# A change to a kernel

A Trainium2 kernel in raw Bass for eight cores. Each change is traced through the code before it is run; then its result is given, and at the end why.

## The inputs

From the reference program:

~~~python
D_MODEL = 1024
BATCH = 1
SEQ = 2048
DEPTH = 1
N_MIXERS = 3
D_FF = 4 * D_MODEL
RMS_EPS = 1e-6
NEG_INF = -1e30
NUM_BUCKETS = 32
REL_MAX_DISTANCE = 2048
DA_HEAD_DIM = 64
DA_HEADS = D_MODEL // (2 * DA_HEAD_DIM)
DA_Q_BLOCK = 128
LRU_WIDTH = D_MODEL
LRU_BLOCK_WIDTH = 256
LRU_BLOCKS = LRU_WIDTH // LRU_BLOCK_WIDTH
CONV_WIDTH = 4
LRU_C = 8.0
DIL_HEAD_DIM = 64
DIL_HEADS = D_MODEL // DIL_HEAD_DIM
DIL_PATTERNS = ((128, 1), (512, 4), (2048, 16))
DIL_GROUPS = len(DIL_PATTERNS)
BAND_BLOCK = 128
N_BIAS_COLS = 2 * DA_HEADS
kernel_name = 'hybrid_diffattn_rglru_dilated_adaln'
_drawn_inputs = setup_inputs
def setup_inputs(seed: int = 0) -> dict:
    key = jax.random.key(seed)
    ks = iter(jax.random.split(key, 40))
    n_a = len(range(0, DEPTH, N_MIXERS))
    n_b = len(range(1, DEPTH, N_MIXERS))
    n_c = len(range(2, DEPTH, N_MIXERS))
    D, W = D_MODEL, LRU_WIDTH
    def nrm(shape, scale):
        return jax.random.normal(next(ks), shape, jnp.float32) * scale
    def gain(shape):
        return 1.0 + nrm(shape, 0.05)
    inp = {}
    inp['x'] = nrm((BATCH, SEQ, D), 1.0)
    inp['c'] = nrm((BATCH, D), 1.0)
    inp['rel_bias'] = nrm((NUM_BUCKETS, N_BIAS_COLS), 0.5)
    inp['w_ada'] = nrm((DEPTH, D, 6 * D), 0.5 * D ** -0.5)
    inp['b_ada'] = nrm((DEPTH, 6 * D), 0.02)
    inp['norm_mix'] = gain((DEPTH, D))
    inp['norm_mlp'] = gain((DEPTH, D))
    inp['mlp_w1'] = nrm((DEPTH, D, D_FF), D ** -0.5)
    inp['mlp_w2'] = nrm((DEPTH, D_FF, D), D_FF ** -0.5)
    inp['da_w_qkv'] = nrm((n_a, D, 3 * D), D ** -0.5)
    inp['da_w_o'] = nrm((n_a, D, D), D ** -0.5)
    inp['da_q_gain'] = gain((n_a, DA_HEAD_DIM))
    inp['da_k_gain'] = gain((n_a, DA_HEAD_DIM))
    inp['da_lam_q1'] = nrm((n_a, DA_HEAD_DIM), 0.1)
    inp['da_lam_k1'] = nrm((n_a, DA_HEAD_DIM), 0.1)
    inp['da_lam_q2'] = nrm((n_a, DA_HEAD_DIM), 0.1)
    inp['da_lam_k2'] = nrm((n_a, DA_HEAD_DIM), 0.1)
    inp['da_sub_gain'] = gain((n_a, 2 * DA_HEAD_DIM))
    inp['lru_w_in'] = nrm((n_b, D, 2 * W), D ** -0.5)
    inp['lru_conv_w'] = nrm((n_b, CONV_WIDTH, W), CONV_WIDTH ** -0.5)
    inp['lru_conv_b'] = nrm((n_b, W), 0.02)
    inp['lru_w_x'] = nrm((n_b, LRU_BLOCKS, LRU_BLOCK_WIDTH, LRU_BLOCK_WIDTH), LRU_BLOCK_WIDTH ** -0.5)
    inp['lru_b_x'] = nrm((n_b, W), 0.02)
    inp['lru_w_a'] = nrm((n_b, LRU_BLOCKS, LRU_BLOCK_WIDTH, LRU_BLOCK_WIDTH), LRU_BLOCK_WIDTH ** -0.5)
    inp['lru_b_a'] = nrm((n_b, W), 0.02)
    a_c = jax.random.uniform(next(ks), (n_b, W), jnp.float32, minval=0.9, maxval=0.999)
    a0 = a_c ** (1.0 / LRU_C)
    inp['lru_a_param'] = jnp.log(a0) - jnp.log1p(-a0)
    inp['lru_w_out'] = nrm((n_b, W, D), W ** -0.5)
    inp['dil_w_qkv'] = nrm((n_c, D, DIL_GROUPS * 3 * D), D ** -0.5)
    inp['dil_w_o'] = nrm((n_c, D, D), D ** -0.5)
    inp['dil_q_gain'] = gain((n_c, DIL_HEAD_DIM))
    inp['dil_k_gain'] = gain((n_c, DIL_HEAD_DIM))
    return inp
def setup_inputs(seed=0):
    import zlib
    import numpy as np
    out = dict(_drawn_inputs(seed))
    spreads = {}
    factors = {'norm_mix': 8.0,
     'da_q_gain': 8.0,
     'da_k_gain': 8.0,
     'da_lam_q1': 8.0,
     'da_lam_k1': 28.46,
     'da_lam_q2': 8.0,
     'da_lam_k2': 8.0,
     'da_sub_gain': 4.732,
     'norm_mlp': 3.26}
    for name, (base, spread) in spreads.items():
        noise = np.random.default_rng([zlib.crc32(name.encode()), seed]).standard_normal(out[name].shape)
        drawn = base * np.exp(spread * noise) if base else spread * noise
        out[name] = __import__('jax').numpy.asarray(drawn.astype(out[name].dtype))
    for name, factor in factors.items():
        out[name] = (out[name] * factor).astype(out[name].dtype)
    return out
~~~

## The kernel

This version passes the check below. Parts that the changes do not touch are left out, as marked.

~~~python
import itertools
import math
from contextlib import ExitStack
import concourse.bass as bass
import numpy as np
from concourse import mybir
F32 = mybir.dt.float32
F32R = mybir.dt.float32r
ALU = mybir.AluOpType
ACT = mybir.ActivationFunctionType
CORES = 8
P = 128
D = 1024
S = 2048
F = 4 * D
DB = D // P
HD = 64
HEADS = D // (2 * HD)
BANK = 512
OWN = S // CORES
# ... lines 21 to 24 left out
BUCKETS = 32
REL_MAX = 2048
MASK = 1e30
DIAG = CORES * (P - 1) + S + CORES
# ... lines 29 to 32 left out
FB = FC // P
LAMBDA = 8 * DB + 3
VECTORS = LAMBDA + 4
def f32(ap):
    return ap.bitcast(F32)
# ... lines 38 to 47 left out
class Scratch:
    def __init__(self, nc):
        def dram(name, shape):
            return nc.dram_tensor(name, shape, F32, kind="Internal").ap()
        self.gates = dram("gates", (2, D))
        self.bias_row = dram("bias_row", (2 * HEADS, DIAG))
# ... lines 54 to 56 left out
class Persist:
    def __init__(self, nc, ctx):
        def sb(name, shape, dt=F32):
            return ctx.enter_context(nc.sbuf_tensor(name, shape, dt))
        self.ident = sb("ident", [P, P])
# ... lines 62 to 66 left out
        self.mod = sb("mod", [P, 6 * DB])
        self.affine = sb("affine", [P, 2, DB])
        self.c_silu = sb("c_silu", [P, DB])
        self.neg_lambda = sb("neg_lambda", [P, 1])
        self.columns = sb("columns", [P, VECTORS])
        self.b_ada = self.columns[:, 0:6 * DB]
        self.norm_gain = self.columns[:, 6 * DB:8 * DB].rearrange("p (n b) -> p n b", b=DB)
        self.q_gain, self.k_gain, self.sub_gain = (self.columns[:, n:n + 1] for n in range(8 * DB, LAMBDA))
class Shared:
    def __init__(self, nc, ctx, ahead):
        def sem(name):
            return ctx.enter_context(nc.semaphore(name))
# ... lines 79 to 95 left out
        self.wo_in = [sem(f"wo_in{h}") for h in range(HEADS)]
    def in_turn(self, ctx, *uses):
        tensors = []
        for n, use in enumerate(uses):
            with ExitStack() as earlier:
                of = ctx if n == len(uses) - 1 else earlier
# ... lines 102 to 148 left out
def projection_units():
    units, normed = [], 0
    for chunk, (kind, half) in enumerate((("v", 0), ("k", 0), ("k", 1), ("q", 0), ("q", 1), ("v", 1))):
        tiles = TILES if kind == "q" else S // P
        for t in range(tiles):
            units.append(Unit(len(units), normed, chunk, kind, half * (BANK // P), t, t == 0, t == tiles - 1))
            normed += kind != "v"
    return units
def keep_busy(nc, keep, ps, n):
    for _ in range(n):
        nc.tensor.matmul(ps, keep.ones[:], keep.ident[:], start=True, stop=True)
def project(nc, ins, keep, scr, shared):
    GT = BANK
    GN = GT // P
    GROUPS = S // GT
    HB = DB // 2
# ... lines 165 to 170 stand in the diff
    LJ = LATE_N // P
    PARTS = 4
    RAW = DB // 2
    ROWS = -(-DIAG // BANK)
    MAPS = BANK // HD
    COLUMN = {"k": D, "q": 0, "v": 2 * D}
    PEND = 7
    SPREAD_AFTER = 8
# ... lines 179 to 184 stand in the diff
    HAND_ON = units[-8].n
    TOKENS = S // P
    lasts = [u.n for u in units if u.last]
# ... lines 188 to 190 left out
    LATE_AT |= {n: (1 + k // 2, k % 2 * HB, k % 2 * HB + HB) for k, n in enumerate(halves[:2 * (LATES - 1)])}
    LATE_SUM_AFTER = {n + (2 if n < TOKENS else 1): m for n, (m, start, stop) in LATE_AT.items() if stop == DB}
    LATE_LOAD_AT = {max(n - 2, TOKENS - 3): [] for n in LATE_AT}
    for n, (m, start, stop) in LATE_AT.items():
        if start == 0:
            LATE_LOAD_AT[max(n - 2, TOKENS - 3)].append(m)
# ... lines 197 to 200 left out
    with ExitStack() as ctx:
        def sb(name, shape, dt=F32, of=ctx):
            return of.enter_context(nc.sbuf_tensor(name, shape, dt))
        def pb(name, shape):
            return ctx.enter_context(nc.psum_tensor(name, shape, F32))
        def sem(name):
            return ctx.enter_context(nc.semaphore(name))
        with ExitStack() as first_use:
            sb("h_hi_front", [P, DB, HALF], of=first_use)
            row = sb("row", [2 * HEADS, DIAG], of=first_use)
# ... lines 211 to 219 stand in the diff
        with ExitStack() as second_use:
            whole_low = sb("squares_lo", [P, TILES, DB, HALF], of=second_use)
        with ExitStack() as first_use:
            sb("h_lo_front", [P, DB, HALF], of=first_use)
            ada = sb("ada_early", [P, ADA_BUFS, HB, BANK], of=first_use)
# ... lines 225 to 239 left out
        ps_t = [pb(f"ps_q{i}", [P, BANK]) for i in range(2)]
        ps_b = pb("ps_b", [P, BANK])
        ps_mod = pb("ps_mod", [P, 6 * DB])
        ps_vec = ps[2]
        c_in = sem("c_in")
        rel_in = sem("rel_in")
        small_in = sem("small_in")
        hot_in = sem("hot_in")
        ada_in = [sem(f"ada_in{i}") for i in range(ADA_BUFS)]
# ... lines 249 to 253 left out
        row_out = sem("row_out")
        const_ok = sem("const_ok")
        ident_ok = sem("ident_ok")
# ... lines 257 to 267 stand in the diff
        xsq_ok = sem("xsq_ok")
        xsum_ok = sem("xsum_ok")
        own_ok = sem("own_ok")
# ... lines 271 to 285 left out
        ss_ok = sem("ss_ok")
        sd_ok = sem("sd_ok")
        rs_ok = sem("rs_ok")
# ... lines 289 to 295 stand in the diff
        early_acc = (acc[:].rearrange("p h n -> p (h n)"), kn[:])
        def columns(chunk):
            u = next(u for u in units if u.chunk == chunk)
            return slice(COLUMN[u.kind] + u.head * P, COLUMN[u.kind] + u.head * P + BANK)
# ... lines 300 to 336 left out
                          ).then_inc((x_next_in if g >= 2 else x_in)[half], 16)
        with nc.Block() as block:
            @block.sync
# ... lines 340 to 347 stand in the diff
                def store(u):
                    tokens = slice(u.tile * P, (u.tile + 1) * P)
                    heads = slice(u.head, u.head + BANK // P)
                    if u.kind == "v":
                        sp.wait_ge(whole_ok, u.n + 1)
                        to = scr.v[heads, :, u.tile].rearrange("h p e -> p h e")
                    else:
                        sp.wait_ge(qk_ok, u.of_kind + 1)
                        to = (scr.k if u.kind == "k" else scr.q)[heads, :, tokens].rearrange("h p s -> p h s")
# ... lines 357 to 361 left out
                    sp.dma_start(to, output_of(u).rearrange("p (h e) -> p h e", e=P)).then_inc(done_out[u.n % 2], 16)
                def hand_on():
                    for i in range(2):
                        sp.wait_ge(done_out[i], 16 * (LAST_V // 2))
                    sp.wait_ge(mod_mm, EARLY + LATES)
                    shared.load_q(sp, scr, 0)
                    sp.wait_ge(w_lo_ok, W_CHUNKS * DB)
# ... lines 369 to 375 stand in the diff
                    shared.load_k(sp, scr, 1)
                    for half in range(2):
                        shared.load_v(sp, scr, 0, half)
                    shared.load_bias(sp, scr, 1)
                with nc.allow_non_contiguous_dma(reason="a column of a small vector"):
                    sp.dma_start(ccol[:, 0, :], ins["c"][0].rearrange("(b p) -> p b", p=P)).then_inc(c_in, 16)
                for half in range(2):
# ... lines 383 to 385 left out
                    for d in range(half * RAW, (half + 1) * RAW):
                        sp.dma_start(raw(d), w_v[:, d, columns(0)]).then_inc(w_in[d // 2], 16)
                for half in range(2):
                    load_x(sp, 1, half)
                for n in range(ADA_BUFS, 2 * EARLY):
                    load_ada(n)
                for u in units:
                    if u.n >= 2:
                        store(units[u.n - 2])
                    if u.n == HAND_ON:
                        hand_on()
                        sp.wait_ge(exp_a, 3)
                        for n, first in enumerate((2 * DB, 5 * DB)):
                            sp.dma_start(scr.gates[n].rearrange("(b p) -> b p", p=P), kn[first:first + DB, 0:P]
                                         ).then_inc(shared.gates_out, 16)
                for u in units[-2:]:
# ... lines 402 to 419 stand in the diff
                    if chunk > W_CHUNKS - 3:
                        for d in range(0, DB, 2):
# ... lines 422 to 432 stand in the diff
                        load_x(pool, g, half)
                load_w(1)
                for u in units:
# ... lines 436 to 443 left out
            @block.scalar
            def _(act):
                def load_small():
# ... lines 447 to 464 stand in the diff
                    nc.scalar.copy(row[:, n * BANK:n * BANK + w], ps_t[n % 2][0:2 * HEADS, 0:w]).then_inc(row_ok, 1)
                def scaled_hi(g, d):
                    if d % HB == 0:
# ... lines 468 to 471 left out
                        if g == 0:
                            act.wait_ge(affine_ok, d // HB + 1)
                    nc.scalar.activation(group(h_hi, g, d), x_part(d), ACT.Copy, scale=keep.affine[:, 0, d:d + 1]
                                         ).then_inc(hhi_ok, 1)
                def split(chunk, d):
# ... lines 477 to 479 left out
                    nc.scalar.copy(w_hi[:, d], raw_of(chunk, d)).then_inc(w_hi_ok, 1)
                def held(u):
                    act.wait_ge(unit_mm, u.n + 1)
                    nc.scalar.copy(pend(u), ps[u.n % 4][:]).then_inc(pend_ok, 1)
# ... lines 484 to 487 left out
                def x_deviations(n):
                    act.wait_ge(root_mm, n + 1)
                    at = slice(n * GN, n * GN + GN) if n < GROUPS else slice(TOKENS, TOKENS + TILES)
                    nc.scalar.activation(root[:, at], ps_t[0][:, at], ACT.Sqrt, bias=keep.eps[:], scale=1.0 / D
                                         ).then_inc(xsd_ok, 1)
                def shift_copy(chunk):
# ... lines 494 to 496 left out
                    nc.scalar.copy(shift_b[:], ps_b[:]).then_inc(shift_all, 1)
# ... lines 498 to 500 left out
                def deviations(u):
                    at = u.of_kind % 2
                    act.wait_ge(ss_ok, u.of_kind + 1)
                    nc.scalar.activation(ms[:, at], ms[:, at], ACT.Sqrt, bias=keep.eps[:], scale=1.0 / HD
                                         ).then_inc(sd_ok, 1)
                def gained(u):
                    act.wait_ge(t_mm, u.of_kind + 1)
                    stored(act, u)
                    gain = keep.k_gain if u.kind == "k" else keep.q_gain
# ... lines 510 to 527 stand in the diff
                    for d in range(half * HB, (half + 1) * HB):
                        scaled_hi(0, d)
                        split(0, d)
# ... lines 531 to 545 left out
                    act.wait_ge(xsum_ok, SUMS * 2)
                    for d in range(half * HB, (half + 1) * HB):
                        scaled_hi(2, d)
# ... lines 549 to 555 stand in the diff
                for d in range(DB):
                    if d in (0, 4):
                        for n in range(2):
# ... lines 559 to 563 left out
                for u in units[TOKENS - 1:]:
# ... lines 565 to 580 left out
                    if u.n == LAST_V + 5:
                        act.wait_ge(lam_mm, 1)
                        nc.scalar.activation(lam[:, 2:4], ps_b[:, 0:2], ACT.Exp).then_inc(exp_a, 1)
                        nc.scalar.copy(kn[0:6 * DB, 0:P], ps_t[0][0:6 * DB, 0:P]).then_inc(exp_a, 1)
            @block.vector
            def _(dve):
                def sum_early(m):
                    if m >= 2:
                        dve.wait_ge(mod_mm, m - 1)
                    out = early_acc[m % 2]
                    for b in range(DB):
                        n = 2 * m + b // HB
                        if b % HB == 0:
                            dve.wait_ge(ada_in[n % ADA_BUFS], 16 * (n // ADA_BUFS + 1))
                        c, w = keep.c_silu[:, b:b + 1], ada[:, n % ADA_BUFS, b % HB]
# ... lines 596 to 602 stand in the diff
                    if u.n not in LATE_AT:
                        return
                    m, start, stop = LATE_AT[u.n]
                    out, w = acc[:, m % 2], late[:, m % 2]
                    for b in range(start, stop)[blocks]:
                        c = keep.c_silu[:, b:b + 1]
                        if b == 0:
                            dve.wait_ge(late_in[m % 2], 16 * (m // 2 + 1))
                            dve.wait_ge(mod_mm, EARLY + max(m - 1, 0))
# ... lines 612 to 621 stand in the diff
                    nc.vector.tensor_tensor(keep.mod[:, at], ps_b[:, cols], keep.b_ada[:, at], ALU.add).then_inc(mod_d, 1)
                    dve.wait_ge(mod_d, 2 + half)
                    nc.vector.scalar_tensor_tensor(out=keep.affine[:, 0, cols], in0=keep.mod[:, at], scalar=1.0,
                                                   in1=keep.norm_gain[:, 0, cols], op0=ALU.add, op1=ALU.mult
                                                   ).then_inc(affine_ok, 1)
                def shifts(half):
                    dve.wait_ge(mod_mm, 2 + half + 1)
                    at = slice(half * HB, (half + 1) * HB)
                    nc.vector.tensor_tensor(keep.mod[:, at], ps_mod[:, at], keep.b_ada[:, at], ALU.add).then_inc(mod_d, 1)
                    dve.wait_ge(mod_d, 4 + half)
                def scaled_lo(g, d):
                    dve.wait_ge(hhi_ok, DB * g + d + 1)
                    nc.vector.scalar_tensor_tensor(out=group(h_lo, g, d), in0=x_part(d), scalar=keep.affine[:, 0, d:d + 1],
                                                   in1=f32(group(h_hi, g, d)), op0=ALU.mult, op1=ALU.subtract
                                                   ).then_inc(hlo_ok, 1)
                def x_sums(g):
# ... lines 638 to 641 left out
                    nc.vector.tensor_tensor(low, low, high, ALU.add).then_inc(xsum_ok, 1)
                    dve.wait_ge(xsum_ok, SUMS * g + 1)
                    nc.vector.tensor_tensor(low[:, 0:2], low[:, 0:2], low[:, 2:4], ALU.add).then_inc(xsum_ok, 1)
                    dve.wait_ge(xsum_ok, SUMS * g + 2)
                    nc.vector.tensor_tensor(summed(g), low[:, 0], low[:, 1], ALU.add).then_inc(xsum_ok, 1)
# ... lines 647 to 650 left out
                def split(chunk, d):
                    dve.wait_ge(w_hi_ok, chunk * DB + d + 1)
                    nc.vector.tensor_tensor(w_lo[:, d], raw_of(chunk, d), f32(w_hi[:, d]), ALU.subtract).then_inc(w_lo_ok, 1)
                def shifted(chunk, blocks):
                    out = shifts_of(chunk)
                    for d in blocks:
                        shift = keep.mod[:, d:d + 1]
                        loaded(dve, chunk, d)
                        if d == 0:
                            if chunk == W_CHUNKS - 2:
                                dve.wait_ge(mod_mm, EARLY + LATES)
# ... lines 662 to 673 left out
                def whole(u):
# ... lines 675 to 686 left out
                    src = pend(u) if u.n < PEND else ps[u.n % 4][:]
# ... lines 688 to 690 left out
                def sums(u):
# ... lines 692 to 694 left out
                    nc.vector.tensor_reduce(ms[:, u.of_kind % 2], ps[u.n % 4][:].rearrange("p (g d) -> p g d", d=HD),
                                            mybir.AxisListType.X, ALU.add).then_inc(ss_ok, 1)
# ... lines 697 to 699 left out
                def scaled(u):
                    dve.wait_ge(rs_ok, u.of_kind + 1)
                    maps = lambda a: a.rearrange("p (g d) -> p g d", d=HD)
                    nc.vector.tensor_tensor(maps(kn[:]), maps(kn[:]),
                                            ms[:, u.of_kind % 2].rearrange("p (g b) -> p g b", b=1).to_broadcast([P, MAPS, HD]),
                                            ALU.mult).then_inc(kn_ok, 1)
                def rest_of_modulation():
                    dve.wait_ge(mod_mm, EARLY + LATES)
                    nc.vector.tensor_tensor(keep.mod[:, 2 * DB:], ps_mod[:, 2 * DB:], keep.b_ada[:, 2 * DB:], ALU.add
                                            ).then_inc(mod_d, 1)
                    dve.wait_ge(mod_d, 6)
                    nc.vector.scalar_tensor_tensor(out=keep.affine[:, 1, :], in0=keep.mod[:, 4 * DB:5 * DB], scalar=1.0,
                                                   in1=keep.norm_gain[:, 1, :], op0=ALU.add, op1=ALU.mult)
                    first, second = (keep.columns[0:HD, LAMBDA + n:LAMBDA + 4:2] for n in range(2))
                    nc.vector.tensor_tensor(lam[0:HD, 0:2], first, second, ALU.mult).then_inc(mod_d, 1)
                def lambda_all():
                    dve.wait_ge(exp_a, 2)
                    nc.vector.scalar_tensor_tensor(out=keep.neg_lambda[:], in0=lam[:, 3:4], scalar=-LAMBDA_INIT,
                                                   in1=lam[:, 2:3], op0=ALU.add, op1=ALU.subtract)
                nc.vector.memset(keep.eps[:], EPS)
                nc.vector.memset(keep.one[:], 1.0)
# ... lines 721 to 744 stand in the diff
                sum_early(1)
                affine(1)
                for d in range(HB, DB):
                    scaled_lo(0, d)
                    split(0, d)
# ... lines 750 to 755 stand in the diff
                sum_early(3)
                x_sums(1)
                for d in range(DB):
# ... lines 759 to 765 left out
                for u in units:
# ... lines 767 to 790 left out
                    if normed:
# ... lines 792 to 797 left out
                        sum_late(u, slice(3, HB))
# ... lines 799 to 812 left out
            @block.tensor
            def _(pe):
                def bias_row(n):
# ... lines 816 to 828 stand in the diff
                        to = ps_b if m < 2 else ps_mod
                        at = m % 2 * EJ + j
                        mm = nc.tensor.matmul(to[:, at:at + 1], early_acc[m % 2][:, j * P:(j + 1) * P], keep.one[:],
# ... lines 832 to 838 stand in the diff
                        mm = nc.tensor.matmul(ps_mod[:, at:at + 1], acc[:, m % 2, j * P:(j + 1) * P], keep.one[:],
                                              start=True, stop=True)
                    mm.then_inc(mod_mm, 1)
                def spread_shift(chunk):
# ... lines 843 to 845 left out
                    nc.tensor.matmul(ps_b[:], keep.ones[:], shifts_of(chunk), start=True, stop=True).then_inc(shift_mm, 1)
                def square_sums(g):
# ... lines 848 to 850 left out
                    for k in range(GN):
                        at = g * GN + k
                        mm = nc.tensor.matmul(ps_t[0][:, at:at + 1], summed(g)[:, k * P:(k + 1) * P], keep.one[:],
                                              start=True, stop=True)
                    mm.then_inc(root_mm, 1)
                def own_square_sums():
                    pe.wait_ge(own_ok, GROUPS)
                    pe.wait_ge(xsd_ok, GROUPS)
                    for t in range(TILES):
                        at = TOKENS + t
                        mm = nc.tensor.matmul(ps_t[0][:, at:at + 1], own_sum[:, t], keep.one[:], start=True, stop=True)
                    mm.then_inc(root_mm, 1)
                def gates_and_lambda():
                    pe.wait_ge(mod_d, 6)
                    pe.wait_ge(qk_ok, units[LAST_V - 1].of_kind + 1)
                    nc.tensor.transpose(ps_t[0][0:6 * DB, 0:P], keep.mod[:], keep.ident[:])
                    pe.wait_ge(mod_d, 7)
# ... lines 868 to 870 left out
                def block_of(u, d):
# ... lines 872 to 875 left out
                    for k, (h, w) in enumerate(((h_hi, w_hi), (h_hi, w_lo), (h_lo, w_hi))):
                        mm = nc.tensor.matmul(ps[u.n % 4][:], h[:, half, d, tokens], w[:, d], start=(d == 0 and k == 0),
                                              stop=(d == DB - 1 and k == 2))
                    return mm
                def product(u):
# ... lines 881 to 887 left out
                    for d in range(DB):
# ... lines 889 to 892 left out
                        mm = block_of(u, d)
                        if u.last:
                            mm.then_inc(w_free, 1)
# ... lines 896 to 898 left out
                    else:
                        mm.then_inc(unit_mm, 1)
                def transposes(u):
# ... lines 902 to 906 left out
                    square = (keep.mirror if u.kind == "q" else keep.ident)[:]
                    for k in range(BANK // P):
                        at = slice(k * P, (k + 1) * P)
# ... lines 910 to 928 stand in the diff
                        mm = block_of(u, d)
                        if d == DB - 1:
                            mm.then_inc(unit_mm, 1)
                for u in units[4:]:
                    product(u)
                    if u.n in SUM_AFTER:
                        early_columns(SUM_AFTER[u.n])
                    if u.n in ROOTS_AFTER:
                        square_sums(ROOTS_AFTER[u.n])
# ... lines 938 to 954 left out
def attend(nc, ins, keep, scr, shared, ahead, o_all, dens):
# ... lines 956 to 985 left out
        at = (0 if tile else S) + c * BANK
        return slice(at, at + BANK)
    wo_v = ins["da_w_o"][0].rearrange("(h p) n -> h p n", p=P)
    with ExitStack() as ctx:
        def sb(name, shape, dt=F32):
            return ctx.enter_context(nc.sbuf_tensor(name, shape, dt))
        def pb(name, shape):
            return ctx.enter_context(nc.psum_tensor(name, shape, F32))
        def sem(name):
            return ctx.enter_context(nc.semaphore(name))
# ... lines 996 to 1002 left out
        ps_t = [pb(f"ps_t{i}", [P, BANK]) for i in range(2)]
# ... lines 1004 to 1030 left out
        with nc.Block() as block:
            @block.sync
            def _(sp):
# ... lines 1034 to 1042 left out
                def load_wo(half):
                    sp.wait_ge(add_ok, 2 * N * (HEADS - 1 + half))
# ... lines 1045 to 1066 left out
                for n, gate in enumerate((shared.gate1, ahead.gate2)):
                    sp.dma_start(gate[:], scr.gates[n:n + 1].to_broadcast([P, D])).then_inc(shared.gates_in, 16)
            @block.tensor
            def _(pe):
                def scores(n):
# ... lines 1072 to 1078 left out
                    cols = slice(tile * P, (tile + 1) * P)
                    keys = slice(c * BANK, (c + 1) * BANK)
                    for m in range(2):
                        at = slice(m * HD, (m + 1) * HD)
                        mm = nc.tensor.matmul(ps_s[n % 2][:, m], q[at, h % 2, cols], shared.k[h % 2][at, keys],
                                              start=True, stop=True)
                    mm.then_inc(s_mm, 1)
                def transposes(n):
# ... lines 1087 to 1092 left out
                    for k in range(QB):
                        at = start + k * P
                        rows = seen(tile, c * QB + k)
                        mm = nc.tensor.transpose(ps_t[n % 2][:, k * P:k * P + rows],
                                                 sc[0:rows, h % 2, 0, at:at + P], keep.ident[0:rows, 0:rows])
                    mm.then_inc(t_mm, 1)
                def values(n):
# ... lines 1100 to 1107 left out
                    for kb in range(c * QB, (c + 1) * QB):
                        cols = slice(0, OWN - kb * (P // CORES))
                        mm = nc.tensor.matmul(ps_o[h % 2][:, cols], shared.values_of(h)[:, kb], p[:, kb, cols], start=(kb == 0),
                                              stop=(kb == KB - 1))
                    mm.then_inc(pv_mm, 1)
                def mean_square(h):
                    pe.wait_ge(osq_ok, h + 1)
                    for t in range(TILES):
                        mm = nc.tensor.matmul(ps_o[h % 2][:, t:t + 1], o_sq[:, t * P:(t + 1) * P], keep.mean_e[:], start=True,
                                              stop=True)
                    mm.then_inc(var_mm, 1)
# ... lines 1119 to 1140 left out
            def _(act):
# ... lines 1142 to 1148 left out
                def weights(n):
# ... lines 1150 to 1155 left out
                    nc.scalar.copy(p[:, c * QB:(c + 1) * QB, at:at + rows],
                                   ps_t[n % 2][:].rearrange("p (k q) -> p k q", q=P)[:, :, 0:rows]).then_inc(p_ok, 1)
# ... lines 1158 to 1168 left out
                def variance(h):
                    act.wait_ge(var_mm, h + 1)
                    nc.scalar.copy(shared.var[:, h], ps_o[h % 2][:, 0:TILES]).then_inc(var_out, 1)
                def output_weights_hi(h):
                    act.wait_ge(shared.wo_in[h], 16)
                    act.wait_ge(s_mm, N * (HEADS - 1))
                    nc.scalar.copy(shared.wo_part(0, h), shared.wo_raw[0][:, h]).then_inc(wohi_ok, 1)
# ... lines 1176 to 1178 left out
                def normed_hi():
                    act.wait_ge(on_ok, 1)
                    nc.scalar.copy(head_cols(shared.o_hi, 0), head_cols(o_all, 0)).then_inc(ohi_ok, 1)
# ... lines 1182 to 1204 left out
            def _(pool):
                def output_weights_lo(h):
                    pool.wait_ge(wohi_ok, h + 1)
                    nc.gpsimd.tensor_tensor(shared.wo_part(1, h), shared.wo_raw[0][:, h], f32(shared.wo_part(0, h)),
                                            ALU.subtract).then_inc(wolo_ok, 1)
# ... lines 1210 to 1212 left out
            def _(dve):
# ... lines 1214 to 1235 left out
                def weigh_on(n):
# ... lines 1237 to 1239 left out
                    nc.vector.scalar_tensor_tensor(out=coef[:, i, 1:2], in0=dens[:, tile, h:h + 1],
                                                   scalar=keep.neg_lambda[:], in1=coef[:, i, 0:1], op0=ALU.mult,
                                                   op1=ALU.mult).then_inc(coef_ok, 1)
                def combine(n):
# ... lines 1244 to 1248 left out
                    nc.vector.scalar_tensor_tensor(out=a, in0=b, scalar=coef[:, 1 - tile, 1:2], in1=a, op0=ALU.mult,
                                                   op1=ALU.add).then_inc(comb_ok, 1)
                def mean_squares():
                    den = dens[:].rearrange("p t h -> p h t")
                    nc.vector.scalar_tensor_tensor(out=shared.den_sq[:], in0=den, scalar=EPS, in1=den, op0=ALU.mult,
                                                   op1=ALU.mult).then_inc(den_ok, 1)
# ... lines 1255 to 1297 left out
def roots_as_diagonals(nc, keep, shared, g):
    ident = keep.ident[:].rearrange("p (b n) -> p b n", b=1)
# ... lines 1300 to 1302 left out
class Ahead:
    RAWS = 2
    def place(self, nc, ctx, ins):
        def sb(name, shape, dt=F32):
            return ctx.enter_context(nc.sbuf_tensor(name, shape, dt))
        def sem(name):
            return ctx.enter_context(nc.semaphore(name))
# ... lines 1310 to 1326 left out
def mix(nc, keep, o_all, dens, shared, ins, ahead):
    GROUPS = HEADS // GH
    LAST = 5
    HB = DB // 2
    halves = [slice(n * BANK, (n + 1) * BANK) for n in range(D // BANK)]
    with ExitStack() as ctx:
        def sb(name, shape, dt=F32):
            return ctx.enter_context(nc.sbuf_tensor(name, shape, dt))
        def pb(name, shape):
            return ctx.enter_context(nc.psum_tensor(name, shape, F32))
        def sem(name):
            return ctx.enter_context(nc.semaphore(name))
# ... lines 1339 to 1375 left out
        with nc.Block() as block:
# ... lines 1377 to 1514 left out
            def _(pe):
# ... lines 1516 to 1521 left out
                def output(h, t, n):
# ... lines 1523 to 1527 left out
                    for k, (o, w) in enumerate(((o_hi, wo_hi), (o_hi, wo_lo), (o_lo, wo_hi))):
                        mm = nc.tensor.matmul(ps_y[t][:, halves[n]], o[:, h, rows], w[:, halves[n]],
# ... lines 1530 to 1540 left out
                def transposes(t):
                    pe.wait_ge(xn_ok, t + 1)
                    for half in range(2):
                        if t:
                            pe.wait_ge(hf_second if half else hf_first, t)
                        for d in range(half * HB, (half + 1) * HB):
                            mm = nc.tensor.transpose(ps_g[half][:, d % HB * P:(d % HB + 1) * P], xn[:, d * P:(d + 1) * P],
# ... lines 1548 to 1560 left out
def mlp(nc, ahead, out):
# ... lines 1562 to 1565 left out
    with ExitStack() as ctx:
        def sb(name, shape, dt=F32):
            return ctx.enter_context(nc.sbuf_tensor(name, shape, dt))
        def pb(name, shape):
            return ctx.enter_context(nc.psum_tensor(name, shape, F32))
        def sem(name):
            return ctx.enter_context(nc.semaphore(name))
# ... lines 1573 to 1590 left out
        with nc.Block() as block:
# ... lines 1592 to 1666 left out
            def _(pe):
                def hidden(i):
                    pe.wait_ge(w1lo_ok, i + 1)
                    for fb in range(FB):
# ... lines 1671 to 1673 left out
                        cols = slice(fb * P, (fb + 1) * P)
                        for d in range(DB):
                            for k, (w, h) in enumerate(((w1_hi, ahead.h_hi), (w1_hi, ahead.h_lo), (w1_lo, ahead.h_hi))):
                                mm = nc.tensor.matmul(ps_h[n % (2 * FB)][:, 0:OWN], w[i % 2][:, d, cols], h[:, d],
                                                      start=(d == 0 and k == 0), stop=(d == DB - 1 and k == 2))
                        mm.then_inc(h_mm, 1)
                def second(i):
# ... lines 1681 to 1683 left out
                    for t in range(TILES):
                        rows = slice(t * P, (t + 1) * P)
                        for n, at in enumerate(halves):
                            for fb in range(FB):
                                for k, (g, w) in enumerate(((g_hi, w2_hi), (g_hi, w2_lo), (g_lo, w2_hi))):
                                    mm = nc.tensor.matmul(ps_y[t][:, at], g[:, i % 2, fb, rows], w[i % 2][:, fb, at],
# ... lines 1690 to 1701 left out
        keep = Persist(nc, ctx)
# ... lines 1703 to 1716 left out
def build_program(nc, shapes):
    ins = {name: nc.dram_tensor(f"in_{name}", shape, F32, kind="ExternalInput").ap() for name, shape in shapes.items()}
# ... lines 1719 to 1722 left out
def own_tokens(core):
    row = np.arange(OWN)
# ... lines 1725 to 1731 left out
    for core in range(CORES):
# ... lines 1733 to 1741 left out
    for core in range(CORES):
        out[0, own_tokens(core)] = r.results[core]["out"]
    return out
~~~

## The check

Each version is built for the chip and then run in the instruction-level simulator with its race detector on. The run must end, and the outputs must be finite and agree with the reference within bounds. A version can fail by a data race, a semaphore race, a deadlock, NaN or inf, wrong values, a read of memory that it has not written, or a refusal by the build. The simulator fills memory that was never written with NaN and refuses most reads of bytes that still belong to an earlier tile.

## Change 1, to the kernel above

~~~diff
--- before.py
+++ after.py
@@ -165,6 +165,7 @@
     ADA_BUFS = 4
     EARLY_COLUMN = (D, D + BANK, 0, BANK)
     EARLY = len(EARLY_COLUMN)
+    SUMMED = EARLY - 1
     EJ = BANK // P
     LATE_N = 256
     LATES = 4 * D // LATE_N
@@ -179,6 +180,8 @@
     SUM_AFTER = {6: 2, 7: 3}
     ROOTS_AFTER = {5: 0, 7: 1, 10: 2, 13: 3}
     SUMS = 3
+    GAINS = 8 * DB
+    ROWS_FIRST = 3
     units = projection_units()
     W_CHUNKS = units[-1].chunk + 1
     LAST_V = units[-1].n - (S // P - 1)
@@ -211,9 +214,9 @@
             rel = sb("rel", [BUCKETS + 1, 2 * HEADS], of=first_use)
             rel_hi = sb("rel_hi", [BUCKETS + 1, 2 * HEADS], F32R, of=first_use)
             rel_lo = sb("rel_lo", [BUCKETS + 1, 2 * HEADS], F32R, of=first_use)
-            hot_r = sb("hot_r", [BUCKETS + 1, 2, BANK], F32R, of=first_use)
-            hot = sb("hot", [BUCKETS + 1, DIAG], of=first_use)
-            vectors = sb("vectors", [VECTORS, P], of=first_use)
+            hot = sb("hot", [BUCKETS + 1, DIAG], F32R, of=first_use)
+            vectors = sb("vectors", [GAINS, P], of=first_use)
+            gains = sb("gains", [VECTORS - GAINS, P], of=first_use)
         with ExitStack() as second_use:
             whole_h = sb("pend", [P, TILES, DB, HALF], of=second_use)
         h_hi = sb("h_hi", [P, TILES, DB, HALF], F32R)
@@ -257,11 +260,14 @@
         exp_a = sem("exp_a")
         first_d = sem("first_d")
         lam_mm = sem("lam_mm")
-        hot_ok = sem("hot_ok")
         row_mm = sem("row_mm")
         row_ok = sem("row_ok")
         vec_mm = sem("vec_mm")
+        gains_in = sem("gains_in")
+        gains_mm = sem("gains_mm")
+        gains_ok = sem("gains_ok")
         acc_ok = sem("acc_ok")
+        half_mm = sem("half_mm")
         mod_mm = sem("mod_mm")
         mod_d = sem("mod_d")
         affine_ok = sem("affine_ok")
@@ -289,7 +295,8 @@
         kn_ok = sem("kn_ok")
         t_mm = sem("t_mm")
         qk_ok = sem("qk_ok")
-        SMALL = 4 + 2 * 6
+        SMALL = 3
+        GAIN_LOADS = 1 + 2 * 6
         ada_v = ins["w_ada"][0].rearrange("(b p) n -> p b n", p=P)
         x_v = ins["x_t"].rearrange("(b p) s -> p b s", p=P)
         w_v = ins["da_w_qkv"][0].rearrange("(b p) n -> p b n", p=P)
@@ -340,8 +347,12 @@
             def _(sp):
                 def load_ada(n):
                     m, half = divmod(n, 2)
-                    if n >= ADA_BUFS:
-                        sp.wait_ge(acc_ok, DB * ((n - ADA_BUFS) // 2) + HB * (half + 1))
+                    if n == ADA_BUFS:
+                        sp.wait_ge(half_mm, 1)
+                    elif n == ADA_BUFS + 1:
+                        sp.wait_ge(mod_mm, 1)
+                    elif n > ADA_BUFS:
+                        sp.wait_ge(acc_ok, HB * (half + 1))
                     at = slice(EARLY_COLUMN[m], EARLY_COLUMN[m] + BANK)
                     sp.dma_start(ada[:, n % ADA_BUFS], ada_v[:, half * HB:(half + 1) * HB, at]
                                  ).then_inc(ada_in[n % ADA_BUFS], 16)
@@ -369,7 +380,7 @@
                     sp.wait_ge(shift_ok, W_CHUNKS * DB)
                     shared.load_k(sp, scr, 0)
                     sp.wait_ge(row_out, 16)
-                    sp.wait_ge(acc_ok, (EARLY + LATES) * DB)
+                    sp.wait_ge(acc_ok, (SUMMED + LATES) * DB)
                     shared.load_bias(sp, scr, 0)
                     shared.load_q(sp, scr, 1)
                     sp.wait_ge(unit_mm, HAND_ON)
@@ -402,18 +413,27 @@
                     store(u)
             @block.gpsimd
             def _(pool):
+                def load_gains():
+                    loads = [(gains[2:3], ins["da_sub_gain"])]
+                    pairs = ("da_q_gain", "da_k_gain", None, "da_lam_q1", "da_lam_k1", "da_lam_q2", "da_lam_k2")
+                    for n, name in enumerate(pairs):
+                        for half in range(2 if name else 0):
+                            loads.append((gains[n:n + 1, half * HD:half * HD + HD], ins[name]))
+                    assert len(loads) == GAIN_LOADS
+                    for to, src in loads:
+                        pool.dma_start(to, src).then_inc(gains_in, 16)
                 def load_late(m):
                     if m < 2:
                         pool.wait_ge(hlo_ok, DB * GROUPS)
                         pool.wait_ge(xsum_ok, SUMS * GROUPS)
                     else:
-                        pool.wait_ge(acc_ok, DB * (EARLY + m - 1))
+                        pool.wait_ge(acc_ok, DB * (SUMMED + m - 1))
                     at = slice(2 * D + m * LATE_N, 2 * D + (m + 1) * LATE_N)
                     pool.dma_start(late[:, m % 2], ada_v[:, :, at]).then_inc(late_in[m % 2], 16)
                 def load_w(chunk):
                     before = chunk - 2 if chunk == W_CHUNKS - 1 else chunk - 1
                     if chunk == W_CHUNKS - 2:
-                        pool.wait_ge(acc_ok, DB * (EARLY + LATES))
+                        pool.wait_ge(acc_ok, DB * (SUMMED + LATES))
                     else:
                         pool.wait_ge(w_lo_ok, (before + 1) * DB)
                         pool.wait_ge(shift_ok, (before + 1) * DB)
@@ -422,11 +442,13 @@
                             pool.wait_ge(w_next_in[d // 2], 32 * (chunk - 1))
                     for d in range(DB):
                         pool.dma_start(raw_of(chunk, d), w_v[:, d, columns(chunk)]).then_inc(w_next_in[d // 2], 16)
+                pool.dma_start(hot[:], ins["buckets"].bitcast(F32R)).then_inc(hot_in, 16)
                 for n, (square, base, step) in enumerate(((keep.ident, 0, -1), (keep.mirror, 1 - P, 1))):
                     nc.gpsimd.memset(square[:], 0.0).then_inc(ident_ok, 1)
                     pool.wait_ge(ident_ok, 2 * n + 1)
                     nc.gpsimd.affine_select(out=square[:], in_=square[:], compare_op=ALU.not_equal, fill=1.0,
                                             base=base, pattern=[[step, P]], channel_multiplier=1).then_inc(ident_ok, 1)
+                load_gains()
                 pool.wait_ge(ada_in[ADA_BUFS - 1], 16 * 2)
                 for g in range(2, GROUPS):
                     for half in range(2):
@@ -447,18 +469,10 @@
                     row = lambda a: a.rearrange("(b p) -> b p", p=P)
                     loads = [(vectors[0:6 * DB], row(ins["b_ada"][0])),
                              (vectors[6 * DB:7 * DB], row(ins["norm_mix"][0])),
-                             (vectors[7 * DB:8 * DB], row(ins["norm_mlp"][0])),
-                             (vectors[8 * DB + 2:8 * DB + 3], ins["da_sub_gain"])]
-                    pairs = ("da_q_gain", "da_k_gain", None, "da_lam_q1", "da_lam_k1", "da_lam_q2", "da_lam_k2")
-                    for n, name in enumerate(pairs):
-                        for half in range(2 if name else 0):
-                            loads.append((vectors[8 * DB + n:8 * DB + n + 1, half * HD:half * HD + HD], ins[name]))
+                             (vectors[7 * DB:8 * DB], row(ins["norm_mlp"][0]))]
                     assert len(loads) == SMALL
                     for to, src in loads:
                         act.dma_start(to, src).then_inc(small_in, 16)
-                def round_hot(n):
-                    w = min(BANK, DIAG - n * BANK)
-                    nc.scalar.copy(hot_r[:, n % 2, 0:w], hot[:, n * BANK:n * BANK + w]).then_inc(hot_ok, 1)
                 def bias_row(n):
                     w = min(BANK, DIAG - n * BANK)
                     act.wait_ge(row_mm, n + 1)
@@ -510,18 +524,12 @@
                     nc.scalar.activation(done[:, u.n % 2], ps_t[u.of_kind % 2][:], ACT.Copy, scale=gain[:]
                                          ).then_inc(qk_ok, 1)
                 act.dma_start(rel[0:BUCKETS, :], ins["rel_bias"]).then_inc(rel_in, 16)
-                act.dma_start(hot[:], ins["buckets"]).then_inc(hot_in, 16)
+                load_small()
                 act.wait_ge(const_ok, 1)
                 act.wait_ge(c_in, 16)
                 nc.scalar.activation(ccol[:, 1, :], ccol[:, 0, :], ACT.Exp, scale=-1.0).then_inc(exp_a, 1)
-                load_small()
-                act.wait_ge(hot_in, 16)
-                for n in range(2):
-                    round_hot(n)
                 for n in range(ROWS):
                     bias_row(n)
-                    if n + 2 < ROWS:
-                        round_hot(n + 2)
                 act.wait_ge(row_ok, ROWS)
                 act.dma_start(scr.bias_row, row[:]).then_inc(row_out, 16)
                 for half in range(2):
@@ -549,7 +557,7 @@
                 held(units[PEND - 1])
                 x_deviations(1)
                 for half in range(2):
-                    act.wait_ge(acc_ok, DB * EARLY)
+                    act.wait_ge(acc_ok, DB * SUMMED)
                     x_squares(2, half)
                 shift_copy(0)
                 x_deviations(2)
@@ -596,7 +604,7 @@
                         if b == 0:
                             a = nc.vector.tensor_scalar(out, w, c, None, ALU.mult)
                         else:
-                            dve.wait_ge(acc_ok, m * DB + b)
+                            dve.wait_ge(acc_ok, (m - 1) * DB + b)
                             a = nc.vector.scalar_tensor_tensor(out=out, in0=w, scalar=c, in1=out, op0=ALU.mult, op1=ALU.add)
                         a.then_inc(acc_ok, 1)
                 def sum_late(u, blocks):
@@ -612,10 +620,22 @@
                             dve.wait_ge(root_mm, GROUPS)
                             a = nc.vector.tensor_scalar(out, w[:, b], c, None, ALU.mult)
                         else:
-                            dve.wait_ge(acc_ok, (EARLY + m) * DB + b)
+                            dve.wait_ge(acc_ok, (SUMMED + m) * DB + b)
                             a = nc.vector.scalar_tensor_tensor(out=out, in0=w[:, b], scalar=c, in1=out, op0=ALU.mult,
                                                                op1=ALU.add)
                         a.then_inc(acc_ok, 1)
+                def first_affine():
+                    dve.wait_ge(half_mm, 1)
+                    at, cols = slice(DB, DB + HB), slice(0, HB)
+                    nc.vector.tensor_tensor(keep.mod[:, at], ps_mod[:, cols], keep.b_ada[:, at], ALU.add).then_inc(first_d, 1)
+                    dve.wait_ge(first_d, 7)
+                    dve.wait_ge(mod_mm, 1)
+                    nc.vector.tensor_tensor(keep.mod[:, at], keep.mod[:, at], ps_b[:, cols], ALU.add
+                                            ).then_inc(mod_d, 1)
+                    dve.wait_ge(mod_d, 2)
+                    nc.vector.scalar_tensor_tensor(out=keep.affine[:, 0, cols], in0=keep.mod[:, at], scalar=1.0,
+                                                   in1=keep.norm_gain[:, 0, cols], op0=ALU.add, op1=ALU.mult
+                                                   ).then_inc(affine_ok, 1)
                 def affine(half):
                     dve.wait_ge(mod_mm, half + 1)
                     at, cols = slice(DB + half * HB, DB + (half + 1) * HB), slice(half * HB, (half + 1) * HB)
@@ -721,24 +741,22 @@
                 nc.vector.memset(keep.mean_e[:], 1.0 / P)
                 nc.vector.memset(keep.ones[:], 1.0)
                 nc.vector.memset(rel[BUCKETS:BUCKETS + 1, :], MASK).then_inc(const_ok, 1)
+                dve.wait_ge(rel_in, 16)
+                nc.vector.tensor_scalar(rel[0:BUCKETS, :], rel[0:BUCKETS, :], -1.0, None, ALU.mult).then_inc(first_d, 1)
+                dve.wait_ge(first_d, 1)
+                nc.vector.tensor_copy(rel_hi[:], rel[:]).then_inc(first_d, 1)
+                dve.wait_ge(first_d, 2)
+                nc.vector.tensor_tensor(rel_lo[:], rel[:], f32(rel_hi[:]), ALU.subtract).then_inc(first_d, 1)
                 dve.wait_ge(exp_a, 1)
                 nc.vector.tensor_scalar(ccol[:, 1, :], ccol[:, 1, :], 1.0, None, ALU.add).then_inc(first_d, 1)
-                dve.wait_ge(first_d, 1)
+                dve.wait_ge(first_d, 4)
                 nc.vector.reciprocal(ccol[:, 1, :], ccol[:, 1, :]).then_inc(first_d, 1)
-                dve.wait_ge(first_d, 2)
+                dve.wait_ge(first_d, 5)
                 nc.vector.tensor_tensor(keep.c_silu[:], ccol[:, 0, :], ccol[:, 1, :], ALU.mult).then_inc(first_d, 1)
-                dve.wait_ge(rel_in, 16)
-                nc.vector.tensor_scalar(rel[0:BUCKETS, :], rel[0:BUCKETS, :], -1.0, None, ALU.mult).then_inc(first_d, 1)
-                dve.wait_ge(first_d, 4)
-                nc.vector.tensor_copy(rel_hi[:], rel[:]).then_inc(first_d, 1)
-                dve.wait_ge(first_d, 5)
-                nc.vector.tensor_tensor(rel_lo[:], rel[:], f32(rel_hi[:]), ALU.subtract).then_inc(first_d, 1)
-                dve.wait_ge(first_d, 3)
-                sum_early(0)
                 dve.wait_ge(vec_mm, 1)
-                nc.vector.tensor_copy(keep.columns[:], ps_vec[:, 0:VECTORS]).then_inc(mod_d, 1)
+                nc.vector.tensor_copy(keep.columns[:, 0:GAINS], ps_vec[:, 0:GAINS]).then_inc(mod_d, 1)
                 dve.wait_ge(mod_d, 1)
-                affine(0)
+                first_affine()
                 for d in range(HB):
                     scaled_lo(0, d)
                     split(0, d)
@@ -750,6 +768,10 @@
                 x_sums(0)
                 for d in range(DB):
                     scaled_lo(1, d)
+                dve.wait_ge(gains_mm, 1)
+                nc.vector.tensor_copy(keep.columns[:, GAINS:VECTORS], ps_mod[:, 6 * DB - (VECTORS - GAINS):6 * DB]
+                                      ).then_inc(gains_ok, 1)
+                dve.wait_ge(gains_ok, 1)
                 nc.vector.tensor_scalar(keep.q_gain[:], keep.q_gain[:], -(HD ** -0.5), None, ALU.mult)
                 nc.vector.tensor_scalar(keep.sub_gain[:], keep.sub_gain[:], 1.0 - LAMBDA_INIT, None, ALU.mult)
                 sum_early(2)
@@ -816,13 +838,27 @@
                     w = min(BANK, DIAG - n * BANK)
                     if n >= 2:
                         pe.wait_ge(row_ok, n - 1)
-                    pe.wait_ge(hot_ok, n + 1)
+                    pe.wait_ge(hot_in, 16)
                     for part, r in enumerate((rel_hi, rel_lo)):
-                        mm = nc.tensor.matmul(ps_t[n % 2][0:2 * HEADS, 0:w], r[:], hot_r[:, n % 2, 0:w],
+                        mm = nc.tensor.matmul(ps_t[n % 2][0:2 * HEADS, 0:w], r[:], hot[:, n * BANK:n * BANK + w],
                                               start=(part == 0), stop=(part == 1))
                     mm.then_inc(row_mm, 1)
+                def first_columns(half):
+                    pe.wait_ge(ada_in[half], 16)
+                    for j in range(EJ):
+                        to = ps_b if half else ps_mod
+                        for b in range(HB):
+                            mm = nc.tensor.matmul(to[:, j:j + 1], ada[:, half, b, j * P:(j + 1) * P],
+                                                  keep.c_silu[:, half * HB + b:half * HB + b + 1], start=(b == 0),
+                                                  stop=(b == HB - 1))
+                    mm.then_inc(mod_mm if half else half_mm, 1)
+                def gains_to_columns():
+                    pe.wait_ge(gains_in, 16 * GAIN_LOADS)
+                    at = slice(6 * DB - (VECTORS - GAINS), 6 * DB)
+                    nc.tensor.transpose(ps_mod[:, at], gains[:], keep.ident[0:VECTORS - GAINS, 0:VECTORS - GAINS]
+                                        ).then_inc(gains_mm, 1)
                 def early_columns(m):
-                    pe.wait_ge(acc_ok, (m + 1) * DB)
+                    pe.wait_ge(acc_ok, m * DB)
                     if m % 2:
                         pe.wait_ge(mod_d, m + 1)
                     for j in range(EJ):
@@ -832,7 +868,7 @@
                                               start=True, stop=True)
                     mm.then_inc(mod_mm, 1)
                 def late_columns(m):
-                    pe.wait_ge(acc_ok, (EARLY + m + 1) * DB)
+                    pe.wait_ge(acc_ok, (SUMMED + m + 1) * DB)
                     pe.wait_ge(mod_d, 5)
                     for j in range(LJ):
                         at = 2 * DB + m * LJ + j
@@ -910,19 +946,24 @@
                         mm = nc.tensor.transpose(ps_t[u.of_kind % 2][:, at], kn[:, at], square)
                     mm.then_inc(t_mm, 1)
                 pe.wait_ge(const_ok, 1)
+                pe.wait_ge(first_d, 3)
+                for n in range(ROWS_FIRST):
+                    bias_row(n)
                 pe.wait_ge(first_d, 6)
-                for n in range(ROWS):
+                first_columns(0)
+                for n in range(ROWS_FIRST, ROWS):
                     bias_row(n)
                 pe.wait_ge(ident_ok, 4)
                 pe.wait_ge(small_in, 16 * SMALL)
-                nc.tensor.transpose(ps_vec[:, 0:VECTORS], vectors[:], keep.ident[0:VECTORS, 0:VECTORS]).then_inc(vec_mm, 1)
-                early_columns(0)
-                pe.wait_ge(mod_d, 1)
+                nc.tensor.transpose(ps_vec[:, 0:GAINS], vectors[:], keep.ident[0:GAINS, 0:GAINS]).then_inc(vec_mm, 1)
+                first_columns(1)
                 pe.wait_ge(row_ok, ROWS)
                 keep_busy(nc, keep, ps_t[0][:, 0:P], 8)
+                pe.wait_ge(mod_d, 1)
                 for d in range(DB):
                     if d == HB - 1:
                         early_columns(1)
+                        gains_to_columns()
                     pe.wait_ge(hlo_ok, d + 1)
                     pe.wait_ge(w_lo_ok, d + 1)
                     for u in units[:4]:
~~~

### Trace

1. Hunks in order.
- SUMMED = 3 counts the early chunks still summed on Vector. GAINS = 64, ROWS_FIRST = 3.
- `hot_r` goes. `hot` becomes F32R [33, 3072], `vectors` [64, 128], and `gains` [7, 128] is new.
- Semaphores: `hot_ok` goes; `gains_in`, `gains_mm`, `gains_ok` and `half_mm` come. SMALL = 3, GAIN_LOADS = 13.
- `load_ada` waits change for n = 4 to 7.
- The `acc_ok` bases move from EARLY to SUMMED on SP, Pool, Act, DVE and PE.
- Pool now loads `hot` and `gains`; Act's `load_small` loads only the three vector blocks, and Act no longer rounds `hot`.
- DVE: `rel` work comes first, `first_affine` replaces `sum_early(0)` and `affine(0)`, and a late copy fills columns 64:71.
- PE: `first_columns(0/1)` write `ps_mod` and `ps_b` columns 0:4; `gains_to_columns` writes `ps_mod` 41:48; the `mod_d` wait moves behind `keep_busy`.

2. Space. `hot_r` gave up 2*512*4 = 4096 bytes per partition and `gains` takes 512, so the first-use stack shrinks.

3. Can `hot` be a float32r DMA target and matmul operand? Both sides are float32r after `ins["buckets"].bitcast(F32R)`. The Trainium skill on DMA says a float32r destination counts as a cast and must be issued from GpSimd, and `pool.dma_start(hot[:], ...)` is. The 0/1 selector named by the buckets matrix needs no rounding if it is one-hot; its construction is left out. DIAG = 8*127+2048+8 = 3072, ROWS = 6, so slices are n*512:(n+1)*512 with none short. PE waits `hot_in` 16, the single load's full count.

4. `first_d` on DVE: rel negate 1, rel_hi 2, rel_lo 3, ccol add 4, reciprocal 5, c_silu 6, first add of `first_affine` 7. The waits are 1, 2, then 4, 5, and 7. PE takes 3 before `bias_row(0)` (rel_hi and rel_lo done) and 6 before `first_columns(0)` (c_silu done). All increments come from one FIFO engine. Counts agree.

5. Start-up cycle? DVE waits `rel_in`, loaded first by Act. Act waits `const_ok` (memsets only) and `c_in`, then gives `exp_a`. PE `bias_row(2)` waits `row_ok` 1, which Act gives after `row_mm` 1. `first_columns(0)` then waits `first_d` 6, needing `exp_a` 1, which Act issues before its `bias_row` calls. Nothing closes a loop.

6. `first_columns`: half 0 sums blocks 0..3 for j = 0..3 in `ps_mod[:, j]`, start at b = 0 and stop at b = 3. Each column group finishes before the next start. Per the PSUM page of the Trainium skill a start clears bits across the bank, not data, so finished columns survive. Half 1 does blocks 4..7 in `ps_b`. Operands are [128,128] and [128,1] fp32. `ada_in[0]` >= 16 is met only by load 0, because load 4 waits `half_mm` 1; `ada_in[1]` likewise, load 5 waiting `mod_mm` 1.

7. `first_affine`: DVE waits `half_mm` 1, writes mod 8:12 from `ps_mod` 0:4 plus b_ada, waits 7, waits `mod_mm` 1, and adds `ps_b` 0:4. `mod_d` becomes 2 and `affine_ok` 1. b_ada is columns 0:48 and norm_gain 48:64, all inside the 64 copied before `mod_d` 1. PE's next `ps_b` write is `early_columns(1)`, which waits `mod_d` 2, so no bank conflict. Does any PE write of `ps_mod` meet the `ps_mod` read? The next follows `early_columns(1)`, hence `mod_d` 2, which is after `first_d` 7.

8. Sums. m = 1: first product gives `acc_ok` 1, later waits are 0+b, end 8. m = 2 ends at 16 and m = 3 at 24. `early_columns(m)` waits 8, 16, 24. Late m = 0 waits 24+b and ends at 32; m = 15 ends at 152 = (3+16)*8. `load_late(2)` waits 8*(3+1) = 32, late 0 done. Chunk use waits 152. `mod_mm` still counts four early increments: `first_columns(1)`, then three `early_columns`. `sum_early(3)` reuses `kn` after `mod_mm` 2, which is `early_columns(1)`.

9. Ada slots. Load 6 takes slot 2 after `acc_ok` 4 (m = 1, b 0..3); load 7 takes slot 3 after 8. Loads 4 and 5 follow the PE reads of slots 0 and 1. `sum_early(2)` waits `ada_in[0]` 32 and `ada_in[1]` 32. Pool's `ada_in[3]` 32 is met by load 7. Closed.

10. `ps_vec` is `ps[2]`. DVE reads it until `mod_d` 1. PE now runs `keep_busy` on `ps_t[0]` first, guarded by `row_ok` 6, and waits `mod_d` 1 before unit 2 writes. Closed.

11. Gains. Rows are 0, 1 q and k gain (two halves each), row 2 the sub gain, rows 3..6 the lambdas: 13 loads, all seven rows full. PE waits 208, the whole sum. `ident` was waited for with `ident_ok` 4. The transpose [7,128] -> [128,7] lands in `ps_mod` 41:48; DVE copies it to columns 64:71 after `gains_mm`, and waits `gains_ok` before scaling q_gain and sub_gain.
   Does PE touch `ps_mod` during that copy? `early_columns(2)` waits `acc_ok` 16, produced by `sum_early(2)`, which DVE issues after the `gains_ok` wait. Late columns overwrite 41:48 later still. Closed.
   Does the later reading of `gains` stall anyone? PE reaches it at d = 3 and needs only Pool's loads, issued before Pool's `ada_in` wait.

12. Reuse of the `gains` bytes. The tensor sits in the first-use space behind 32 KiB of `h_hi_front`, and now lives until PE's d = 3. Group 2 of `h_hi` is written after `xsum_ok` 6; `x_sums(1)` follows the DVE wait on `gains_mm`, so that is ordered. `held(u)` writes `pend` after `unit_mm`, which PE raises after the transpose in program order, and matmuls complete in order. The placement and first waits of `x_squares(0)` are left out; if those squares lay over `gains`, no printed wait would order them. The printed lines do not show such an overlap, so the question stays unproved.

13. `vectors` is read once, by the transpose giving `vec_mm`; `mod_d` 1 and `affine_ok` 1 precede Act's first scaled write. `hot` is read up to `row_mm` 6, which Act waits for in `bias_row(5)`. Act waits `acc_ok` 24 before `x_squares(2)`: `ada` is free, its slots 0 and 1 having been summed again by m = 2.

14. Weighing. Every printed count, bank and lifetime agrees. The riskiest new access is the late `gains` read and its pass through `ps_mod`, closed on PSUM by `pe.wait_ge(acc_ok, m * DB)` at m = 2. The remaining doubt is a race over reused `gains` bytes in unprinted squares code. The forecast is a pass.

Verdict before the run: it passes the check (chance of passing: 68 in 100).

### Result

The version passed the check. It also gave the right result on a Trainium2 chip.

## Why change 1 passed

A near version failed with a data race:

~~~text
PsumBankConflict: PSUM bank conflict (core 0): DVE READ(ps_b) and the earlier PE WRITE(ps_b) both use PSUM bank 6, partitions 0-31, and nothing orders them: the earlier instruction is PE instruction #39 and engine DVE is only synchronized with PE instructions through #29.
Prior Instruction I-2202 :  PE Matmult out=[dt.float32@ps_b_set+10:[[512, 128], [1, 1]]] in=[dt.float32@c_silu_set+5:[[8, 128], [1, 1]], dt.float32@ada_early_set+2816:[[8192, 128], [1, 128]]] start_tensor_calc=False stop_tensor_calc=False tile_size=(128, 128) tile_position=(0, 0) 
[cut]
~~~

From that version to this one (the hunks that bear on the fault; 2 others are left out):

~~~diff
--- before.py
+++ after.py
@@ -628,8 +628,8 @@
                     dve.wait_ge(half_mm, 1)
                     at, cols = slice(DB, DB + HB), slice(0, HB)
-                    nc.vector.tensor_tensor(keep.mod[:, at], ps_b[:, cols], keep.b_ada[:, at], ALU.add).then_inc(first_d, 1)
+                    nc.vector.tensor_tensor(keep.mod[:, at], ps_mod[:, cols], keep.b_ada[:, at], ALU.add).then_inc(first_d, 1)
                     dve.wait_ge(first_d, 7)
                     dve.wait_ge(mod_mm, 1)
-                    nc.vector.tensor_tensor(keep.mod[:, at], keep.mod[:, at], ps_b[:, D // P:D // P + HB], ALU.add
+                    nc.vector.tensor_tensor(keep.mod[:, at], keep.mod[:, at], ps_b[:, cols], ALU.add
                                             ).then_inc(mod_d, 1)
                     dve.wait_ge(mod_d, 2)
@@ -847,10 +847,15 @@
                     pe.wait_ge(ada_in[half], 16)
                     for j in range(EJ):
-                        at = half * (D // P) + j
+                        to = ps_b if half else ps_mod
                         for b in range(HB):
-                            mm = nc.tensor.matmul(ps_b[:, at:at + 1], ada[:, half, b, j * P:(j + 1) * P],
+                            mm = nc.tensor.matmul(to[:, j:j + 1], ada[:, half, b, j * P:(j + 1) * P],
                                                   keep.c_silu[:, half * HB + b:half * HB + b + 1], start=(b == 0),
                                                   stop=(b == HB - 1))
                     mm.then_inc(mod_mm if half else half_mm, 1)
+                def gains_to_columns():
+                    pe.wait_ge(gains_in, 16 * GAIN_LOADS)
+                    at = slice(6 * DB - (VECTORS - GAINS), 6 * DB)
+                    nc.tensor.transpose(ps_mod[:, at], gains[:], keep.ident[0:VECTORS - GAINS, 0:VECTORS - GAINS]
+                                        ).then_inc(gains_mm, 1)
                 def early_columns(m):
                     pe.wait_ge(acc_ok, m * DB)
~~~

The place most easily broken is `first_affine`, where DVE reads the half-0 sums while PE may already be in `first_columns(1)`. The DVE waits before the first add, `vec_mm` 1 and `half_mm` 1, cover PE only through the transpose into `ps_vec`, which stands right before `first_columns(1)`. PE's only gate between the two, `ada_in[1]`, does not wait for that add. What keeps it right is `to = ps_b if half else ps_mod`, with the add reading `ps_mod[:, cols]`: half 1 goes to another bank, and the `ps_b` read comes only after `dve.wait_ge(mod_mm, 1)`.

The near version put both halves in `ps_b`, at columns 0:4 and 8:12. Its message shows DVE READ(ps_b) against PE WRITE(ps_b), bank 6, output `ps_b_set+10`, that is j = 2 of half 1, with DVE synchronized only through PE #29. The columns are disjoint, but the rule, from the message and from the skill page on PSUM, goes by bank and quadrant.

The next PE writes are held too. `early_columns(1)` writes `ps_b` after `mod_d` 2, which DVE raises after both adds. `gains_to_columns` writes `ps_mod` behind it in PE order. `early_columns(2)` waits `acc_ok` 16, which comes after DVE's copy of the gains.

The trace in hindsight. The forecast was right. Steps 6 and 7 decided it: separate banks for the halves, the `ps_b` read behind `mod_mm` 1, and later PE writes behind `mod_d` 2. The weighing named the `ps_mod` gains copy as riskiest; the near run shows the half-sum read was the sharper place.

Step 11 holds: `gains_to_columns` itself waits only for Pool's loads. `early_columns(1)`, right before it, waits `acc_ok` 8 and `mod_d` 2, and DVE raises both before it waits for `gains_mm`, so no cycle follows.

Step 12 left reuse of the `gains` bytes by squares open on left-out lines; the simulator's clean race check settles it for the simulator only. Step 3 rested on an unprinted one-hot matrix; the passing result shows the values are within bounds.

To carry over. When partial results that PE wrote in one burst are split so that another engine reads the first part early, check that PE's next writes go to a different PSUM bank or quadrant, or wait for that read; disjoint columns of one bank and quadrant are not enough.
